# A change to a kernel

A Trainium2 kernel in Tile. Each change is traced through the code before it is run; then its result is given, and at the end why.

## The inputs

From the reference program:

~~~python
D_MODEL = 1024
BATCH = 1
SEQ = 1024
DEPTH = 2
CHUNK = 64
Q_BLOCK = 128
N_MIXERS = 2
N_HEADS = 16
HEAD_DIM = 64
D_ATT = N_HEADS * HEAD_DIM
SSM_GROUP = 16
D_SSM = D_MODEL
N_GROUPS = D_SSM // SSM_GROUP
STATE = 64
_FF_RAW = -(-8 * D_MODEL // 3)
D_FF = -(-_FF_RAW // 256) * 256
N_FOX = (DEPTH + 1) // 2
N_S5 = DEPTH // 2
EPS = 1e-6
DT_MIN = 1e-3
DT_MAX = 1e-1
kernel_name = 'hybrid_fox_s5_sandwich_trunk'
~~~

The reference program's inputs, by name, type and shape:

~~~text
x: float32 [1, 1024, 1024]
fox_w_in: float32 [1, 1024, 4112]
fox_b_f: float32 [1, 16]
fox_q_gain: float32 [1, 64]
fox_k_gain: float32 [1, 64]
fox_w_out: float32 [1, 1024, 1024]
s5_w_in: float32 [1, 1024, 1024]
s5_log_dt: float32 [1, 64]
s5_lam_re: float32 [1, 64, 64]
s5_lam_im: float32 [1, 64, 64]
s5_b_re: float32 [1, 64, 64, 16]
s5_b_im: float32 [1, 64, 64, 16]
s5_c_re: float32 [1, 64, 16, 64]
s5_c_im: float32 [1, 64, 16, 64]
s5_d: float32 [1, 1024]
s5_w_glu: float32 [1, 1024, 1024]
s5_w_out: float32 [1, 1024, 1024]
mix_pre_gain: float32 [2, 1024]
mix_post_gain: float32 [2, 1024]
ffn_pre_gain: float32 [2, 1024]
ffn_post_gain: float32 [2, 1024]
ffn_w_gate: float32 [2, 1024, 2816]
ffn_w_up: float32 [2, 1024, 2816]
ffn_w_down: float32 [2, 2816, 1024]
~~~

## The kernel

This version passes the check below. Parts that the changes do not touch are left out, as marked.

~~~python
import math
from contextlib import ExitStack
import concourse.bass as bass
import concourse.tile as tile
from concourse import mybir
from concourse.masks import make_identity
from concourse._compat import with_exitstack
F32 = mybir.dt.float32
F32R = mybir.dt.float32r
AF = mybir.ActivationFunctionType
ALU = mybir.AluOpType
P = 128
D = 1024
NT = 8
NH = 16
HD = 64
# ... lines 17 to 21 left out
LNEXP = 'natural_log_exp_and_others'
MAGIC = 1.5 * 2.0 ** 23
PROJ = (0, 1)
GP = 0
AX = 1.0
PTB = (2,)
PVB = (3,)
def f32(ap):
    return ap.bitcast(F32)
class Rings:
    def __init__(self, tc, pool, n):
        self.pool, self.n, self.uid, self.r = pool, n, 0, {}
    def set(self, **rings):
        for k, v in rings.items():
            self.r[k] = [list(v), 0]
    def __call__(self, ring, shape=(P, D), dt=F32):
# ... lines 38 to 41 left out
        return self.pool.tile(list(shape), dt, tag=f"p{pg}", name=f"{ring}_{self.uid}")
def weave(*streams):
    st = [[g, 0.0, max(t, 1e-6)] for g, t in streams]
    while st:
        s = min(st, key=lambda e: e[1] / e[2])
        try:
            s[1] += next(s[0])
        except StopIteration:
            st.remove(s)
def run(g):
    for _ in g:
        pass
def chain(*gs):
    for g in gs:
        yield from g
class Trunk:
    def __init__(self, ctx, tc, A, out):
        self.tc, self.nc, self.A, self.out = tc, tc.nc, A, out
# ... lines 60 to 62 left out
        self.hp = mk("hp", 4)
        self.pp = mk("pp", 1)
        self.sm = mk("sm", 4)
        self.psS = mk("psS", 2, space=bass.MemoryType.PSUM)
        self.psb = mk("psb", 1, space=bass.MemoryType.PSUM)
        self.dr = mk("dr", 1, space=bass.MemoryType.DRAM)
        self.uid = 0
        self.R = Rings(tc, self.pp, NPG)
        self.R.set(raw=[0, 1, 2], wh=[3, 4], wl=[5, 6])
        self.B = {}
        c = self.cst
        self.ident = c.tile([P, P], F32, name="ident")
        make_identity(nc, self.ident)
        self.eps = c.tile([P, 1], F32, name="eps")
# ... lines 77 to 82 stand in the diff
        return f"{s}{self.uid}"
    def S(self, name, shape=(P, D)):
        return self.psS.tile(list(shape), F32, tag="S", name=self.nm(name))
    def pb(self, ring, shape=(P, 512)):
        r = self.B.setdefault(ring, [0])
        bank = ring[r[0] % len(ring)]
        r[0] += 1
        return self.psb.tile(list(shape), F32, tag=f"b{bank}", name=self.nm(f"b{bank}_"))
    def small(self, name, shape=(P, 1)):
        return self.sm.tile(list(shape), F32, tag=name, name=self.nm(name))
    def dram(self, name, shape):
        return self.dr.tile(list(shape), F32, tag=name, name=name)
    def bcast(self, v, n, parts=P):
        return bass.AP(tensor=v.tensor, offset=v.offset, ap=[[0, parts], [1, n]])
    def plan(self, *items):
        self.W += items
    def _load(self, i):
        if i < len(self.W) and i == len(self.loaded) and self.W[i][3] in self.done:
            src, shape = self.W[i][:2]
            raw = self.R("raw", shape)
            self.nc.sync.dma_start(raw, src)
            self.loaded.append(raw)
    def _cut(self, i):
        if i < len(self.W) and i == len(self.cut) and self.W[i][4] in self.done:
            self._load(i)
            src, shape, rings = self.W[i][:3]
            raw = self.loaded[i]
            if callable(rings):
                self.cut.append(rings(raw))
            else:
                h, l = self.R(rings[0], shape, F32R), self.R(rings[1], shape, F32R)
                self.split(h, l, raw)
                self.cut.append((h, l))
            self._load(i + 1)
# ... lines 117 to 123 stand in the diff
        for j in range(i, i + 1 + ahead):
            self._cut(j)
        return self.cut[i]
    def cols(self, W, col):
        return (W[:, col:col + P].rearrange("(k p) n -> p k n", p=P), (P, 8, P), ("wh", "wl"), None, None)
    def rows(self, W, row, rings):
        return (W[row:row + P, :], (P, D), rings, None, None)
    def mm3(self, ps, lh, ll, rh, rl, start, stop):
        mm = self.nc.tensor.matmul
        mm(ps, lh, rh, start=start, stop=False)
        mm(ps, lh, rl, start=False, stop=False)
        mm(ps, ll, rh, start=False, stop=stop)
# ... lines 136 to 142 left out
    def new_hT(self):
        return [tuple(self.hp.tile([P, 8, 512], F32R, tag="H", name=self.nm("hT")) for _ in range(2))
                for _ in range(2)]
    def rstd(self, src, junk):
        nc = self.nc
        V = nc.vector
# ... lines 149 to 164 stand in the diff
            ps = self.pb(banks, (P, 4, P))
            for k in range(4):
                nc.tensor.transpose(ps[:, k, :], xn[:, (k0 + k) * P:(k0 + k + 1) * P], self.ident)
            h, l = hl(k0)
            nc.scalar.copy(h, ps)
            nc.vector.tensor_sub(l, ps, f32(h))
    def hT_dst(self, hT, tb):
        h, l = hT[tb // 4]
        c = (tb % 4) * P
        return lambda k0: (h[:, k0:k0 + 4, c:c + P], l[:, k0:k0 + 4, c:c + P])
    def gain(self, ring, v):
        g = self.R(ring)
        self.nc.sync.dma_start(g, self.bcast(v, D))
        return g
    def fox_setup(self):
        nc, A, c = self.nc, self.A, self.cst
# ... lines 181 to 186 left out
        nc.gpsimd.affine_select(out=self.cmask, in_=self.cmask, compare_op=ALU.is_ge, fill=NEG, base=0,
# ... lines 188 to 191 left out
        for nm_, s in (("fox_q_gain", HD ** -0.5), ("fox_k_gain", 1.0)):
            t = c.tile([P, 1], F32, name=nm_ + "c")
            v = A[nm_]
            for i in range(2):
                nc.sync.dma_start(t[i * 64:i * 64 + 64, :],
                                  bass.AP(tensor=v.tensor, offset=v.offset, ap=[[1, HD], [1, 1]]))
            if s != 1.0:
                nc.vector.tensor_scalar_mul(t, t, s)
            self.gcol.append(t)
# ... lines 201 to 243 stand in the diff
        nc.vector.tensor_copy(X[:, 1], ps)
        nc.scalar.copy(Y[:, 0], X[:, 0])
        nc.vector.tensor_sub(Y[:, 1], X[:, 0], f32(Y[:, 0]))
# ... lines 247 to 253 stand in the diff
        nc.scalar.activation(v, p2, AF.Identity, bias=self.meps, scale=-0.5 / HD)
        nc.scalar.activation(Y[:, 0], v, AF.Ln, scale=-2.0)
        nc.scalar.activation(Y[:, 0], r, AF.Exp, scale=-0.5)
        nc.gpsimd.tensor_mul(v, v, r)
        nc.gpsimd.tensor_mul(v, v, r)
        nc.vector.scalar_tensor_tensor(qs, qs, self.gcol[which], r, op0=ALU.mult, op1=ALU.mult)
        nc.vector.scalar_tensor_tensor(qs, v, 1.5, qs, op0=ALU.add, op1=ALU.mult)
        s = slice(hf * 512, hf * 512 + 512)
        qh, ql = st["h"][:, s], st["l"][:, s]
        nc.scalar.copy(qh, qs)
        nc.vector.tensor_sub(ql, qs, f32(qh))
        yield 0.45
    def v_proj(self, w, hT, res, between):
        nc = self.nc
        vt = [self.R("vt", (P, 4, 2, P), F32R) for _ in range(2)]
# ... lines 269 to 282 stand in the diff
                tr(0)
                yield 0.5
            else:
                yield from between
        tr(1)
# ... lines 288 to 307 stand in the diff
            yield from self.qk_norm(0, 0, q)
            yield from self.qk_proj(wk, hT, 0, k)
            yield from self.qk_norm(0, 1, q)
            yield from self.qk_proj(wk, hT, 1, k)
            wv = self.take()
            yield from self.qk_norm(1, 0, k)
        yield from self.v_proj(wv, hT, v, self.qk_norm(1, 1, k))
        res.update(q=(q["h"], q["l"]), k=(k["h"], k["l"]), v=v)
    def gate(self, hp, o, hT, og_d):
        nc = self.nc
        w = self.take()
# ... lines 319 to 325 stand in the diff
        with self.tc.issue_after(a.ins):
            b = nc.scalar.preload_act_table_set(LNEXP)
        nc.vector.tensor_mul(og, o[hp].rearrange("p (a b) -> p b a", b=8), sg.rearrange("p (a b) -> p b a", b=8))
        if hp < 7:
            nc.sync.dma_start(og_d[hp * P:hp * P + P, :], og.rearrange("p a b -> p (a b)"))
        else:
            self.lastk = og
        self.done.add(f"og{hp}" if hp < 7 else "og")
    def attend(self, c, o):
        nc = self.nc
        units = [(h, qb) for h in range(NH) for qb in range(8)]
        An, pt, Pt, pv = {}, {}, {}, {}
        def load_bias(h):
            An[h] = self.R("An")
            nc.sync.dma_start(An[h], self.bcast(self.negc[h:h + 1, :], D))
        def scores(h, qb):
            (qh, ql), (kh, kl) = c[h // 2]["q"], c[h // 2]["k"]
            r = slice(h % 2 * 64, h % 2 * 64 + 64)
            nk = (qb + 1) * P
            qs = slice(qb * P, nk)
            ps = self.S("S")
# ... lines 347 to 351 left out
            nc.vector.tensor_tensor_reduce(out=ps[:, :nk], in0=ps[:, :nk], in1=An[h][:, :nk], op0=ALU.add, op1=ALU.max,
                                           scale=1.0, scalar=-3e38, accum_out=m)
            nc.vector.tensor_scalar_mul(nm, m, -1.0)
            p = Pt[h, qb] = self.R("Pt")
            rs, ri = self.small("rs"), self.small("ri")
            nc.scalar.activation(p[:, :nk], ps[:, :nk], AF.Exp, bias=nm, accum_out=rs)
            nc.vector.reciprocal(ri, rs)
            nc.gpsimd.tensor_scalar(p[:, :nk], p[:, :nk], ri, 1.0, op0=ALU.mult, op1=ALU.mult)
        def transposes(h, qb):
# ... lines 361 to 365 left out
            for g in range(0, qb + 1, 4):
                n = min(4, qb + 1 - g)
                p2 = self.pb(PTB, (P, 4, P))
# ... lines 369 to 374 left out
        def values(h, j):
            h2, vt = h % 2, c[h // 2]["v"]
            if h2 == 0 and j == 0:
                o[h // 2] = self.R("o")
            r = slice(h2 * 64, h2 * 64 + 64)
            if j % 2 == 0:
                pv[h] = self.pb(PVB)
# ... lines 382 to 384 left out
            t = pt.pop((h, j))
            for n_, (kb, i) in enumerate(seq):
                lo = P if kb == last else 0
                nc.tensor.matmul(out[:, lo:], vt[kb // 4][:, kb % 4, h2, :], t[kb // 4][i][:, kb % 4, lo:],
                                 start=(n_ == 0), stop=(n_ == len(seq) - 1))
            if j % 2:
                d = o[h // 2][r, (j // 2) * 512:(j // 2) * 512 + 512]
                nc.scalar.copy(d, pv[h][64 - h2 * 64:128 - h2 * 64])
                nc.vector.tensor_add(d, d, pv[h][r])
        load_bias(0)
        for i in range(len(units) + 3):
            hp = min(i, len(units) - 1) // 16
            if i < len(units):
                h, qb = units[i]
                if qb == 0:
                    yield 0.0, hp
                scores(h, qb)
                if qb == 5 and h + 1 < NH:
                    load_bias(h + 1)
                yield 0.16 * (qb + 1), hp
            if 1 <= i <= len(units):
                h, qb = units[i - 1]
                transposes(h, qb)
                yield 0.11 * (qb + 1), hp
            if i >= 3 and (i - 3) % 2 == 1:
# ... lines 410 to 419 stand in the diff
            while held and held[0][1] <= hp:
                yield held[0][0]
                held.clear()
                for x in att:
# ... lines 424 to 441 stand in the diff
        g1, g2 = self.gain("gn", gpost), self.gain("gn", gpre)
        def after(tb, ps):
            x, y = R("x"), R("y")
            nc.sync.dma_start(x, xload(tb))
            self.norm(ps, g1, y)
            nc.vector.tensor_add(x, x, y)
            nc.sync.dma_start(x_d[:, tb, :], x)
            y = R("y")
            self.norm(x, g2, y)
# ... lines 451 to 463 stand in the diff
        for t, y in pend:
            self.to_fm(y, self.hT_dst(hT, t), (0, 1, 2, 3))
        return hT
    def ffn_plan(self, i, sizes, extra=()):
        A = self.A
        Wg, Wu, Wd = A["ffn_w_gate"][i], A["ffn_w_up"][i], A["ffn_w_down"][i]
        parts, f0 = [], 0
        for n in sizes:
            parts.append(tuple(range(f0, f0 + n)))
            f0 += n
        prev = ()
        for fs in parts + [()]:
            for f in fs[:1]:
                self.plan(self.cols(Wg, f * P), self.cols(Wu, f * P))
            if not fs:
                self.plan(*extra)
            for f in prev:
                self.plan(self.rows(Wd, f * P, ("wdh", "wdl")))
            for f in fs[1:]:
                self.plan(self.cols(Wg, f * P), self.cols(Wu, f * P))
            prev = fs
        return parts
    def ffn(self, parts, hT, finish, hooks={}, extra=0):
        nc, R = self.nc, self.R
        m = [None] * 8
        def gu(f):
            wg = self.take()
            wu = self.take()
            pg, pu = self.S("pg"), self.S("pu")
            s = R("s")
            gh, gl = R("gh", dt=F32R), R("gl", dt=F32R)
            for hf in range(2):
                c = slice(hf * 512, hf * 512 + 512)
                run(self.fm(pg[:, c], wg, hT, hf))
                nc.scalar.activation(s[:, c], pg[:, c], AF.Silu)
                run(self.fm(pu[:, c], wu, hT, hf))
                nc.vector.tensor_mul(s[:, c], s[:, c], pu[:, c])
                nc.scalar.copy(gh[:, c], s[:, c])
                nc.vector.tensor_sub(gl[:, c], s[:, c], f32(gh[:, c]))
            return gh, gl
        def down(fs, g, pi):
            w = [self.take() for f in fs]
            n = len(fs)
            for tb in range(8):
                t = slice(tb * P, tb * P + P)
                if pi == 0:
                    m[tb] = R("m")
                for nh in range(2):
                    c = slice(nh * 512, nh * 512 + 512)
                    ps = self.pb((0, 1, 2, 3))
                    for j in range(n):
                        self.mm3(ps, g[j][0][:, t], g[j][1][:, t], w[j][0][:, c], w[j][1][:, c], j == 0, j == n - 1)
                    if pi == 0:
                        nc.scalar.copy(m[tb][:, c], ps)
                    else:
                        nc.vector.tensor_add(m[tb][:, c], m[tb][:, c], ps)
                if pi == len(parts) - 1:
                    finish(tb, m[tb])
                elif pi == len(parts) - 2 and tb < extra:
                    self.take()
        prev = None
        for pi, fs in enumerate(parts):
            g = [gu(fs[0])]
            if prev is not None:
                down(*prev)
            g += [gu(f) for f in fs[1:]]
            if pi in hooks:
                hooks[pi]()
            prev = (fs, g, pi)
        down(*prev)
    def exp(self, x, out, tmp):
# ... lines 535 to 537 left out
        V.tensor_scalar(n, r, 1.0 / math.log(2.0), MAGIC, op0=ALU.mult, op1=ALU.add)
# ... lines 539 to 541 left out
        V.scalar_tensor_tensor(r, n, -hi, r, op0=ALU.mult, op1=ALU.add)
        V.scalar_tensor_tensor(r, n, hi - math.log(2.0), r, op0=ALU.mult, op1=ALU.add)
        V.tensor_scalar_mul(q, r, 1.0 / 5040)
        for k in (720, 120, 24, 6, 2, 1):
            V.scalar_tensor_tensor(q, q, 1.0 / k, r, op0=ALU.add, op1=ALU.mult)
        V.tensor_scalar(n, n, 127.0, 2.0 ** 23, op0=ALU.add, op1=ALU.mult)
        e = tmp()
        V.tensor_copy(e.bitcast(mybir.dt.int32), n)
        V.scalar_tensor_tensor(q, q, 1.0, e, op0=ALU.add, op1=ALU.mult)
        V.scalar_tensor_tensor(out, x, -87.3, q, op0=ALU.is_ge, op1=ALU.mult)
    def s5_small(self):
        nc, A, c, R = self.nc, self.A, self.cst, self.R
        V = nc.vector
        tt, ts, stt = V.tensor_tensor, V.tensor_scalar, V.scalar_tensor_tensor
        rw = R("s5t0", (32, 8, P))
# ... lines 557 to 568 left out
        ps = self.pb((0, 1, 2, 3), (P, 4, 32))
# ... lines 570 to 605 left out
        nc.scalar.activation(cs, cs, AF.Sin, bias=hpi, scale=-1.0)
        pw = R("pw", (P, 2, 9, 32))
        Pre, Pim = pw[:, 0], pw[:, 1]
        R1, R2 = R("R1", (P, 2, 16, 32)), R("R2", (P, 2, 8, 32))
# ... lines 610 to 617 left out
        kk = R("s5t2", (P, 2, 16, 32))
        def powers(X, top):
            n = 1
            while n < top:
                c_ = min(n, top - n)
                self.cmul(X[:, 0, n + 1:n + 1 + c_], X[:, 1, n + 1:n + 1 + c_], X[:, 0, 1:1 + c_], X[:, 1, 1:1 + c_],
                          X[:, 0, n:n + 1].to_broadcast([P, c_, 32]), X[:, 1, n:n + 1].to_broadcast([P, c_, 32]),
                          kk[:, 0, :c_], kk[:, 1, :c_])
                n += c_
        powers(pw, 8)
        powers(R1, 15)
        powers(R2, 7)
# ... lines 630 to 632 left out
        tt(u1, lre, lre, op=ALU.mult)
        tt(u2, lim, lim, op=ALU.mult)
# ... lines 635 to 637 left out
        for o, (a1, b1, a2, b2), op in ((0, (nre, lre, ai, lim), ALU.add), (1, (ai, lre, nre, lim), ALU.subtract)):
            tt(u2, a1, b1, op=ALU.mult)
            tt(u3, a2, b2, op=ALU.mult)
            tt(u2, u2, u3, op=op)
            tt(z[:, o], u2, u1, op=ALU.mult)
        self.pw, self.R1, self.R2 = pw, R1, R2
    def cmul(self, ore, oim, xr, xi, yr, yi, k1, k2):
        tt = self.nc.vector.tensor_tensor
        tt(k1, xr, yr, op=ALU.mult)
        tt(k2, xi, yi, op=ALU.mult)
        tt(ore, k1, k2, op=ALU.subtract)
        tt(k1, xr, yi, op=ALU.mult)
        tt(k2, xi, yr, op=ALU.mult)
        tt(oim, k1, k2, op=ALU.add)
    def s5_bc(self):
        nc, A, R = self.nc, self.A, self.R
        braw, craw, kk = R("s5u0", (P, 2, 32, 16)), R("s5u1", (P, 2, 4, P)), R("s5u2", (P, 2, 32, 16))
        for i, k in enumerate(("s5_b_re", "s5_b_im")):
            nc.sync.dma_start(braw[:, i], A[k][0].rearrange("(a b) p c -> (b p) a c", b=2))
        for i, k in enumerate(("s5_c_re", "s5_c_im")):
            for q in range(4):
                for j in range(8):
                    nc.sync.dma_start(craw[j * 16:j * 16 + 16, i, q].rearrange("c (b p) -> c b p", b=2),
                                      A[k][0][q * 16 + 2 * j:q * 16 + 2 * j + 2].rearrange("b c p -> c b p"))
        nc.vector.tensor_scalar_mul(braw[:, 1], braw[:, 1], -1.0)
        self.bb, self.cc = R("bb", (P, 2, 32, 16)), R("cc", (P, 2, 32, 16))
        zr, zi = (self.z[:, i, :, None].to_broadcast([P, 32, 16]) for i in range(2))
        self.cmul(self.bb[:, 0], self.bb[:, 1], braw[:, 0], braw[:, 1], zr, zi, kk[:, 0], kk[:, 1])
        for i in range(2):
            ps = self.pb((0, 1, 2, 3), (P, 4, P))
            for q in range(4):
                nc.tensor.transpose(ps[:, q], craw[:, i, q], self.ident)
            nc.scalar.copy(self.cc[:, i], ps.rearrange("p q (a c) -> p (q a) c", c=16))
    def s5_tables(self, ch):
        nc, R = self.nc, self.R
        V, G = nc.vector, nc.gpsimd
        pr = slice(4 * ch, 4 * ch + 4)
        sh = (P, 4, 8, 16)
        def pwr(i, o):
            return self.pw[:, i, o:o + 8, pr].rearrange("p n a -> p a n")[:, :, :, None].to_broadcast(sh)
        def coef(X, i):
            return X[:, i, pr, None, :].to_broadcast(sh)
        def prod(eng, out, x1, y1, x2, y2, op, k):
            eng.tensor_tensor(out, x1, y1, op=ALU.mult)
            eng.tensor_tensor(k, x2, y2, op=ALU.mult)
            eng.tensor_tensor(out, out, k, op=op)
        cp, kg = R("cp", (P, 2, 4, 8, 16)), R("kg", (P, 2, 4, 8, 16))
        prod(G, cp[:, 0], coef(self.cc, 0), pwr(0, 0), coef(self.cc, 1), pwr(1, 0), ALU.add, kg[:, 0])
        prod(G, cp[:, 1], coef(self.cc, 1), pwr(0, 0), coef(self.cc, 0), pwr(1, 0), ALU.subtract, kg[:, 1])
        bp, kv = R("bp", (P, 2, 4, 8, 16)), R("k", (P, 2, 4, 8, 16))
        prod(V, bp[:, 0], coef(self.bb, 0), pwr(0, 1), coef(self.bb, 1), pwr(1, 1), ALU.subtract, kv[:, 0])
        prod(V, bp[:, 1], coef(self.bb, 0), pwr(1, 1), coef(self.bb, 1), pwr(0, 1), ALU.add, kv[:, 1])
        yield 0.1
        ps = self.S("psT", (P, 4, 2, P))
        for q in range(4):
            for i in range(2):
                nc.tensor.transpose(ps[:, q, i], bp[:, i, q].rearrange("p j c -> p (j c)"), self.ident)
        T = R("T", (P, 4, 2, P))
        nc.scalar.copy(T, ps)
        yield 0.9
        dd = self.cst.tile([16, 8, 16], F32, tag="dd", name=self.nm("dd"))
        v = self.A["s5_d"][0]
        nc.sync.dma_start(dd.rearrange("p a b -> p (a b)"),
                          bass.AP(tensor=v.tensor, offset=v.offset + ch * P, ap=[[0, 16], [1, P]]))
        V.tensor_mul(dd, dd, self.ident[0:16, None, 0:16].to_broadcast([16, 8, 16]))
        KT = R("bp", (16, 4, 2, P))
        for gi in range(2):
            pk = self.pb((2, 3), (P, 4, P))
            r = slice(gi * 64, gi * 64 + 64)
# ... lines 707 to 714 left out
        M = R("M", (P, 8, P))
# ... lines 716 to 719 left out
        rot = R("rot", sh[:1] + (2,) + sh[1:])
# ... lines 721 to 724 left out
        kg = R("kg", (P, 2, 4, 8, 16))
# ... lines 726 to 729 left out
    def s5_states(self, ch):
        nc, R = self.nc, self.R
        V = nc.vector
        cp, T, M, rot = self.tab[ch]
        cs, sn = rot[:, 0], rot[:, 1]
        ps = self.S("psu", (P, 8, P))
# ... lines 736 to 747 left out
        Z, k = R("Z", (P, 2, 4, P)), R("k", (P, 2, 4, P))
# ... lines 749 to 758 left out
        S = R("S5", (P, 2, 4, P))
# ... lines 760 to 766 left out
        V.tensor_add(S[:, 1, :, b_], S[:, 1, :, b_], Z[:, 1, :, a])
        self.st[ch] = u, S
        yield 0.1
    def s5_out(self, ch, yT):
        nc, R = self.nc, self.R
        cp, T, M, rot = self.tab[ch]
        u, S = self.st[ch]
        Y = R("Y", (P, 8, P))
        for gi in range(2):
            py = self.pb((2, 3), (P, 4, P))
            r = slice(gi * 64, gi * 64 + 64)
            for q in range(4):
                nc.tensor.matmul(py[:, q], u[:, 2 * q + gi], M[:, 2 * q + gi], start=True, stop=False)
                for i in range(2):
                    nc.tensor.matmul(py[:, q], S[r, i, q], cp[r, i, q].rearrange("p t c -> p (t c)"),
                                     start=False, stop=(i == 1))
            nc.scalar.activation(Y.rearrange("p t (q g c) -> p g q t c", g=2, c=16)[:, gi],
# ... lines 784 to 786 left out
        ps = self.S("psY", (P, 8, P))
        for t in range(8):
            nc.tensor.transpose(ps[:, t], Y[:, t], self.ident)
        for hf in range(2):
            h, l = yT[hf]
            src = ps[:, hf * 4:hf * 4 + 4].rearrange("p a b -> p (a b)")
            nc.scalar.copy(h[:, ch], src)
            nc.vector.tensor_sub(l[:, ch], src, f32(h[:, ch]))
        yield 0.9
    def s5_w_in_cut(self, k):
        def cut(raw):
            if k == 0:
                self.wi5 = self.new_hT()
            for hf in range(2):
                h, l = self.wi5[hf]
                s = raw[:, hf * 512:hf * 512 + 512]
                self.nc.scalar.copy(h[:, k], s)
                self.nc.vector.tensor_sub(l[:, k], s, f32(h[:, k]))
        return cut
    def s5_in(self, tb, y):
        nc = self.nc
        h, l = self.R("ih", (P, 8, P), F32R), self.R("il", (P, 8, P), F32R)
        self.to_fm(y, lambda k0: (h[:, k0:k0 + 4], l[:, k0:k0 + 4]), (0, 1, 2, 3))
        pu = self.S("psU", (P, 2, 512))
        for hf in range(2):
            wh, wl = self.wi5[hf]
            for k in range(8):
                self.mm3(pu[:, hf], h[:, k], l[:, k], wh[:, k], wl[:, k], k == 0, k == 7)
            for c in range(4):
                (nc.scalar.copy if c % 2 else nc.vector.tensor_copy)(
                    self.U[4 * hf + c][:, :, 7 - tb], pu[:, hf, c * P:c * P + P].rearrange("p (g c) -> p g c", c=16))
    def s5_mix(self):
        yT = self.new_hT()
        run(self.s5_states(0))
        for ch in range(8):
            fill = []
            if ch + 1 < 8:
                fill.append(self.s5_states(ch + 1))
            if ch + 2 < 8:
                fill.append(self.s5_tables(ch + 2))
            weave((chain(*fill), 10.0), (self.s5_out(ch, yT), 6.3))
        return yT
    def glu(self, yT, gs_d):
        nc, R = self.nc, self.R
        self.wo_pre = []
        for f in range(8):
            w = self.take()
            gt = R("gt" if f < 7 else "gtk")
            if f >= 1:
                self.wo_pre.append(self.take())
            for hf in range(2):
                s = slice(hf * 512, hf * 512 + 512)
                ps = self.pb((0, 1, 2, 3))
                run(self.fm(ps, w, yT, hf))
# ... lines 841 to 845 left out
            if f < 7:
                nc.sync.dma_start(gs_d[f * P:f * P + P, :], gt)
# ... lines 848 to 851 left out
        self.done.add("gs")
@with_exitstack
def trunk(ctx: ExitStack, tc: tile.TileContext, A, out):
    T = Trunk(ctx, tc, A, out)
    nc, R = T.nc, T.R
    rg = lambda a, b: list(range(a, b))
    Wi = A["fox_w_in"][0]
    og_d = T.dram("og_d", [D, D])
    gs_d = T.dram("gs_d", [D, D])
    x1_d, x2_d, x3_d = (T.dram(f"x{i}_d", [P, 8, D]) for i in (1, 2, 3))
    def wo(W, k):
        return T.rows(W, k * P, ("woh", "wol"))
    def act_plan(src, name):
        def cut(tb):
            def f(raw):
                h, l = R("wh", (P, 8, P), F32R), R("wl", (P, 8, P), F32R)
                T.split(h[:, 0:7], l[:, 0:7], raw)
# ... lines 869 to 876 stand in the diff
        it = [[T.cols(Wi, j * D + (hp + 1) * P) for j in range(3)]] if hp < 7 else []
        if hp:
# ... lines 879 to 924 stand in the diff
    gp = []
    pend, ins = [], []
    def s5_step(tb=None):
        if tb is None or len(pend) > 2:
            T.s5_in(*pend.pop(0))
    def fin0(tb, m):
        if not gp:
            gp.append(T.gain("s", A["ffn_post_gain"][0]))
            gp.append(T.gain("s", A["mix_pre_gain"][1]))
            T.U = [R("U", (P, 8, 8, 16)) for _ in range(8)]
        x, y = R("fx"), R("fy")
        nc.sync.dma_start(x, x1_d[:, tb, :])
        rr = T.rstd(m, y)
        nc.vector.scalar_tensor_tensor(m, m, rr, gp[0], op0=ALU.mult, op1=ALU.mult)
        nc.vector.tensor_add(x, x, m)
        nc.sync.dma_start(x2_d[:, tb, :], x)
        T.norm(x, gp[1], y)
        pend.append((tb, y))
        s5_step(tb)
    T.ffn(parts0, hT, fin0, {4: T.s5_small}, 8)
    T.s5_bc()
    T.tab, T.st = {}, {}
    s5_step()
    s5_step()
    run(T.s5_tables(0))
    run(T.s5_tables(1))
    yT = T.s5_mix()
    T.glu(yT, gs_d)
    R.set(**OUTR)
    hT = T.out_proj(lambda tb: x2_d[:, tb, :], A["mix_post_gain"][1], A["ffn_pre_gain"][1], x3_d)
    R.set(**FFNR)
    R.set(gh=[7, 8, 9, 29], gl=[10, 11, 12, 30], wdh=[13, 14, 15, 31], wdl=[16, 17, 18, 32])
    gp1 = []
    def fin1(tb, m):
        if not gp1:
            R.set(x=[3, 4], y=[5, 6])
            gp1.append(T.gain("s", A["ffn_post_gain"][1]))
        x, y = R("x"), R("y")
        nc.sync.dma_start(x, x3_d[:, tb, :])
        T.norm(m, gp1[0], y)
        nc.vector.tensor_add(x, x, y)
        nc.sync.dma_start(orr[:, tb, :], x)
    T.ffn(parts1, hT, fin1)
_INS = ['x', 'fox_w_in', 'fox_b_f', 'fox_q_gain', 'fox_k_gain', 'fox_w_out', 's5_w_in', 's5_log_dt', 's5_lam_re',
        's5_lam_im', 's5_b_re', 's5_b_im', 's5_c_re', 's5_c_im', 's5_d', 's5_w_glu', 's5_w_out', 'mix_pre_gain',
        'mix_post_gain', 'ffn_pre_gain', 'ffn_post_gain', 'ffn_w_gate', 'ffn_w_up', 'ffn_w_down']
_OUTS = [((1, 1024, 1024), 'float32')]
def kernel(**inputs):
# ... lines 973 to 975 left out
    from concourse import mybir as _mybir
    from concourse.bass_utils import run_bass_kernel_spmd as _run
# ... lines 978 to 984 left out
    for i, (shape, dtype) in enumerate(_OUTS):
        dt = _mybir.dt.from_np(_np.dtype(dtype))
        outs.append(nc.dram_tensor(f"out_{i}_dram", shape, dt, kind="ExternalOutput").ap())
# ... lines 988 to 991 left out
~~~

## The check

Each version is built for the chip and then run in the instruction-level simulator with its race detector on. The run must end, and the outputs must be finite and agree with the reference within bounds. A version can fail by a data race, a semaphore race, a deadlock, NaN or inf, wrong values, a read of memory that it has not written, or a refusal by the build. The simulator fills memory that was never written with NaN and refuses most reads of bytes that still belong to an earlier tile. Tile gives a tile its slot at its first write; tiles of one tag take their slots in the order in which the code first writes them, while other ready work may be reordered; a deadlock over slots is found when the kernel is built.

## Change 1, to the kernel above

~~~diff
--- before.py
+++ after.py
@@ -77,6 +77,7 @@
         nc.vector.memset(self.eps, EPS)
         self.one = c.tile([P, 1], F32, name="one")
         nc.vector.memset(self.one, 1.0)
+        self.lsub, self.proj = nc.vector, PROJ
         self.W, self.loaded, self.cut, self.taken, self.done = [], [], [], 0, {None}
     def nm(self, s):
         self.uid += 1
@@ -117,7 +118,7 @@
             self._load(i + 2)
     def split(self, h, l, src):
         self.nc.scalar.copy(h, src)
-        self.nc.vector.tensor_sub(l, src, f32(h))
+        self.lsub.tensor_sub(l, src, f32(h))
     def take(self, ahead=1):
         i = self.taken
         self.taken += 1
@@ -149,16 +150,21 @@
         ss = self.small("ss")
         nc.scalar.activation(junk, src, AF.Square, accum_out=ss)
         rt = self.small("rt")
-        nc.scalar.activation(rt, ss, AF.Sqrt, bias=self.eps, scale=1.0 / D)
+        self.sqrt = nc.scalar.activation(rt, ss, AF.Sqrt, bias=self.eps, scale=1.0 / D)
         v, t, rr = self.small("vv"), self.small("tt"), self.small("rr")
         V.tensor_scalar(v, ss, -0.5 / D, -0.5 * EPS, op0=ALU.mult, op1=ALU.add)
         V.reciprocal(rr, rt)
         V.scalar_tensor_tensor(t, rr, v, rr, op0=ALU.mult, op1=ALU.mult)
         V.scalar_tensor_tensor(rr, t, 1.5, rr, op0=ALU.add, op1=ALU.mult)
         return rr
-    def norm(self, src, gain, out):
+    def norm(self, src, gain, out, pool=False):
+        nc = self.nc
         rr = self.rstd(src, out)
-        self.nc.vector.scalar_tensor_tensor(out, src, rr, gain, op0=ALU.mult, op1=ALU.mult)
+        if pool:
+            nc.gpsimd.tensor_mul(out, src, gain)
+            self.poolop = nc.gpsimd.tensor_scalar(out, out, rr, 1.0, op0=ALU.mult, op1=ALU.mult)
+        else:
+            nc.vector.scalar_tensor_tensor(out, src, rr, gain, op0=ALU.mult, op1=ALU.mult)
     def to_fm(self, xn, hl, banks):
         nc = self.nc
         for k0 in (0, 4):
@@ -201,43 +207,46 @@
         self.bf = c.tile([NH, 1], F32, name="bf")
         v = A["fox_b_f"]
         nc.sync.dma_start(self.bf, bass.AP(tensor=v.tensor, offset=v.offset, ap=[[1, NH], [1, 1]]))
-        self.wf = self.R("wf", (P, 8, NH))
-        nc.sync.dma_start(self.wf, A["fox_w_in"][0][:, 4 * D:4 * D + NH].rearrange("(k p) n -> p k n", p=P))
+        self.wf = self.R("wf", (P, 8, 64), F32R)
+        raw = f32(self.wf[:, :, 48:64])
+        nc.sync.dma_start(raw, A["fox_w_in"][0][:, 4 * D:4 * D + NH].rearrange("(k p) n -> p k n", p=P))
+        nc.gpsimd.memset(f32(self.wf[:, :, NH:32]), 0.0)
+        nc.gpsimd.tensor_copy(self.wf[:, :, 0:NH], raw)
+        nc.gpsimd.tensor_sub(self.wf[:, :, 32:48], raw, f32(self.wf[:, :, 0:NH]))
         self.negc = self.dram("negc", [NH, D])
-    def forget(self, hT):
+    def forget_logits(self, hT):
         nc, R = self.nc, self.R
-        wfs = R("pt", (P, 8, 48), F32R)
-        nc.vector.memset(f32(wfs), 0.0)
-        nc.scalar.copy(wfs[:, :, 0:NH], self.wf)
-        nc.vector.tensor_sub(wfs[:, :, 32:48], self.wf, f32(wfs[:, :, 0:NH]))
-        z = R("Pt", (NH, D))
-        t1 = R("Pt", (NH, D))
+        wfs = self.wf
+        z, t1, ones = (R("fg", (NH, D)) for _ in range(3))
+        nc.gpsimd.memset(ones, 1.0)
         for hf in range(2):
-            ps = self.pb(PROJ)
+            ps = self.pb(self.proj)
             h, l = hT[hf]
             for k in range(8):
                 if k == 7:
                     for k2 in range(8):
                         nc.tensor.matmul(ps[0:NH], wfs[:, k2, 0:NH], l[:, k2, :], start=False, stop=False)
-                nc.tensor.matmul(ps[0:48], wfs[:, k, :], h[:, k, :], start=(k == 0), stop=(k == 7))
+                nc.tensor.matmul(ps[0:48], wfs[:, k, 0:48], h[:, k, :], start=(k == 0), stop=(k == 7))
             s = slice(hf * 512, hf * 512 + 512)
             nc.scalar.copy(t1[:, s], ps[32:48])
             nc.vector.scalar_tensor_tensor(z[:, s], ps[0:NH], self.bf, t1[:, s], op0=ALU.add, op1=ALU.add)
             yield 3.4
+        self.fgt = z, t1, ones
+    def forget_sum(self):
+        nc = self.nc
+        z, t1, ones = self.fgt
         nc.scalar.activation(t1, z, AF.Abs)
         nc.scalar.activation(t1, t1, AF.Exp, scale=-1.0)
         nc.scalar.activation(t1, t1, AF.Ln, bias=self.one[0:NH])
         nc.vector.tensor_scalar_mul(z, z, -1.0)
         nc.vector.scalar_tensor_tensor(t1, z, 0.0, t1, op0=ALU.max, op1=ALU.add)
-        ones = R("o", (NH, D))
-        nc.vector.memset(ones, 1.0)
         nc.vector.tensor_tensor_scan(z, ones, t1, 0.0, op0=ALU.mult, op1=ALU.add)
         nc.sync.dma_start(self.negc, z)
     def qk_proj(self, w, hT, hf, st):
         nc = self.nc
         if "h" not in st:
             st["h"], st["l"] = self.R("qk", dt=F32R), self.R("qk", dt=F32R)
-        ps = self.pb(PROJ)
+        ps = self.pb(self.proj)
         yield from self.fm(ps, w, hT, hf)
         X, Y = st[hf] = self.R("pt", (P, 2, 512)), self.R("pt", (P, 2, 512), F32R)
         nc.scalar.activation(X[:, 0], ps, AF.Square)
@@ -247,7 +256,7 @@
     def qk_norm(self, which, hf, st):
         nc = self.nc
         X, Y = st[hf]
-        p2 = self.pb(PROJ)
+        p2 = self.pb(self.proj)
         nc.tensor.matmul(p2, self.bones, Y[:, 0], start=True, stop=False)
         nc.tensor.matmul(p2, self.bones, Y[:, 1], start=False, stop=True)
         v, qs, r = X[:, 0], X[:, 1], f32(Y[:, 0])
@@ -269,14 +278,14 @@
         vf = self.R("pt")
         res += vt
         def tr(hf):
-            p2 = self.pb(PROJ, (P, 4, 2, HD))
+            p2 = self.pb(self.proj, (P, 4, 2, HD))
             for i in range(4):
                 tb = hf * 4 + i
                 nc.tensor.transpose(p2[:, i].rearrange("p a b -> p (a b)"), vf[:, tb * P:tb * P + P], self.ident)
             nc.scalar.copy(vt[hf][:, :, :, 0:HD], p2)
             nc.vector.tensor_sub(vt[hf][:, :, :, HD:P], p2, f32(vt[hf][:, :, :, 0:HD]))
         for hf in range(2):
-            ps = self.pb(PROJ)
+            ps = self.pb(self.proj)
             yield from self.fm(ps, w, hT, hf)
             nc.scalar.copy(vf[:, hf * 512:hf * 512 + 512], ps)
             if hf:
@@ -288,20 +297,26 @@
         yield 0.5
     def qkv(self, hT, res, first=False):
         q, k, v = {}, {}, []
-        wq = self.take()
         if first:
-            wk = self.take()
+            self.lsub = self.nc.gpsimd
+            with self.tc.issue_after(self.poolop.ins):
+                wq, wk = self.take(), self.take(0)
+            self.lsub = self.nc.vector
             yield from self.qk_proj(wq, hT, 0, q)
             yield from self.qk_proj(wk, hT, 0, k)
-            self.nc.scalar.preload_act_table_set(LNEXP)
+            yield from self.forget_logits(hT)
+            yield from self.qk_proj(wq, hT, 1, q)
+            self.proj = (0, 1, 2, 3)
+            with self.tc.issue_after(self.sqrt.ins):
+                self.nc.scalar.preload_act_table_set(LNEXP)
+            self.forget_sum()
             yield from self.qk_norm(0, 0, q)
-            yield from self.qk_proj(wq, hT, 1, q)
+            yield from self.qk_proj(wk, hT, 1, k)
+            wv = self.take()
             yield from self.qk_norm(1, 0, k)
-            yield from self.qk_proj(wk, hT, 1, k)
             yield from self.qk_norm(0, 1, q)
-            wv = self.take()
-            yield from self.forget(hT)
         else:
+            wq = self.take()
             yield from self.qk_proj(wq, hT, 0, q)
             yield from self.qk_proj(wq, hT, 1, q)
             wk = self.take()
@@ -319,7 +334,7 @@
         sg = self.R("pt")
         og = self.R("pt" if hp < 7 else "ogk", (P, 8, P))
         for hf in range(2):
-            ps = self.pb(PROJ)
+            ps = self.pb(self.proj)
             yield from self.fm(ps, w, hT, hf)
             nc.scalar.copy(sg[:, hf * 512:hf * 512 + 512], ps)
         a = nc.scalar.activation(sg, sg, AF.Sigmoid)
@@ -410,10 +425,12 @@
                 h, qb = units[i - 3]
                 values(h, qb // 2)
                 yield 0.22 * (qb + 1), hp
-    def fox(self, hT, og_d, begin):
+    def fox(self, hT, og_d, begin, outr):
         c = [{} for _ in range(8)]
         o = [None] * 8
         weave((self.qkv(hT, c[0], first=True), 11.0), (begin, 4.0))
+        self.proj = PROJ
+        self.R.set(pt=list(range(25, 29)))
         att = self.attend(c, o)
         held = [next(att)]
         def until(hp):
@@ -424,18 +441,22 @@
                     held.append(x)
                     break
         for hp in range(8):
-            fill = [] if hp == 7 else [self.qkv(hT, c[hp + 1])]
+            if hp == 7:
+                self.R.set(**outr)
+            fill = [self.pre_out(4)] if hp == 7 else [self.qkv(hT, c[hp + 1])]
             if hp:
                 fill.insert(GP, self.gate(hp - 1, o, hT, og_d))
             weave((until(hp), 28.5 * AX), (chain(*fill), 34.0 * (hp < 7) + 10.4 * (hp > 0)))
-        self.wo_pre = [self.take(), self.take()]
-        g = self.gate(7, o, hT, og_d)
-        next(g)
-        self.wo_pre += [self.take() for _ in range(6)]
-        run(g)
+        run(self.gate(7, o, hT, og_d))
+    def pre_out(self, n):
+        self.wo_pre = []
+        for _ in range(n):
+            self.wo_pre.append(self.take())
+            yield 2.0
     def out_proj(self, xload, gpost, gpre, x_d):
         nc, R = self.nc, self.R
         ws = self.wo_pre
+        act = self.take()
         while len(ws) < 8:
             ws.append(self.take())
         hT = self.new_hT()
@@ -451,13 +472,12 @@
             return y
         pend = []
         for tb in range(8):
-            sh, sl = self.take()
+            sh, sl = act if tb == 0 else self.take()
             ps = self.S("pso")
-            for nh in range(2):
-                c = slice(nh * 512, nh * 512 + 512)
-                for k in range(8):
+            for k in range(8):
+                for c in (slice(0, 512), slice(512, 1024)):
                     self.mm3(ps[:, c], sh[:, k, :], sl[:, k, :], ws[k][0][:, c], ws[k][1][:, c], k == 0, k == 7)
-                if nh == 0 and pend:
+                if k == 3 and pend:
                     t, y = pend.pop(0)
                     self.to_fm(y, self.hT_dst(hT, t), (0, 1, 2, 3))
             pend.append((tb, after(tb, ps)))
@@ -869,8 +889,8 @@
                 T.split(h[:, 7], l[:, 7], T.lastk[:, tb])
                 return h, l
             return f
-        T.plan(*((src[0:7 * P, tb * P:tb * P + P].rearrange("(k p) n -> p k n", p=P), (P, 7, P), cut(tb), name + "6",
-                  name) for tb in range(8)))
+        return [(src[0:7 * P, tb * P:tb * P + P].rearrange("(k p) n -> p k n", p=P), (P, 7, P), cut(tb), name + "6",
+                  name) for tb in range(8)]
     for hp in range(8):
         if hp == 0:
             T.plan(*(T.cols(Wi, j * D) for j in range(3)))
@@ -879,46 +899,50 @@
             it.insert(GP, [T.cols(Wi, 3 * D + (hp - 1) * P)])
         for x in it:
             T.plan(*x)
-    T.plan(wo(A["fox_w_out"][0], 0), wo(A["fox_w_out"][0], 1), T.cols(Wi, 3 * D + 7 * P))
-    T.plan(*(wo(A["fox_w_out"][0], k) for k in range(2, 8)))
-    act_plan(og_d, "og")
+    act = act_plan(og_d, "og")
+    wos = [wo(A["fox_w_out"][0], k) for k in range(8)]
+    T.plan(*wos[:4], T.cols(Wi, 3 * D + 7 * P), act[0], *wos[4:], *act[1:])
     parts0 = T.ffn_plan(0, [1] + [2] * 10 + [1],
                         [T.rows(A["s5_w_in"][0], k * P, T.s5_w_in_cut(k)) for k in range(8)])
     for f in range(8):
         T.plan(T.cols(A["s5_w_glu"][0], f * P))
         if f >= 1:
             T.plan(wo(A["s5_w_out"][0], f - 1))
-    T.plan(wo(A["s5_w_out"][0], 7))
-    act_plan(gs_d, "gs")
+    act = act_plan(gs_d, "gs")
+    T.plan(act[0], wo(A["s5_w_out"][0], 7), *act[1:])
     parts1 = T.ffn_plan(1, [2] * 9 + [4])
     OUTR = dict(woh=rg(7, 15), wol=rg(15, 23), x=[23, 24], y=[25, 26, 27], gn=[28, 29, 30])
     FFNR = dict(gh=rg(7, 10), gl=rg(10, 13), wdh=rg(13, 16), wdl=rg(16, 19), m=rg(19, 27), s=[27, 28])
+    OUT0 = dict(woh=[7, 9, 15, 29, 11, 13, 17, 19], wol=[8, 10, 16, 33, 12, 14, 18, 20], x=[23, 24], y=[25, 26, 27],
+                gn=[21, 22], ogk=[32])
     R.set(**FFNR)
-    R.set(**OUTR)
     R.set(pw=[29], R1=[30], R2=[31], s5t0=[34], s5t1=[32], s5t2=[33], fx=[32], fy=[33, 34, 19], ih=[20, 22], il=[21, 23],
           U=[8, 9, 11, 12, 14, 15, 17, 18], bb=[24], cc=[25], kg=[28], s5u0=[27], s5u1=[28], s5u2=[32],
           cp=[7, 10], T=[13, 20], M=[16, 21], rot=[19, 22], bp=[32], u=[23, 8], Z=[33], k=[34], S5=[26, 9], Y=[27],
           gt=[31, 32], sg5=[33], gtk=[34])
-    R.set(qk=rg(7, 15), vt=rg(15, 19), pth=rg(19, 22), ptl=rg(22, 25), pt=rg(25, 29), An=[29, 30], Pt=[31, 32], o=[33, 34], ogk=[31],
-          x=[7, 8, 9, 10], y=[11, 12, 13], gn=[33], wf=[34])
+    R.set(qk=rg(7, 15), vt=rg(15, 19), pth=rg(19, 22), ptl=rg(22, 25), pt=rg(25, 29) + [23, 24], An=[29, 30], Pt=[31, 32],
+          o=[33, 34], x=[15, 16, 17, 18, 22, 13], y=[11, 12, 14], gn=[33], wf=[34], fg=[19, 20, 21])
     x0 = A["x"][0]
     hT = T.new_hT()
-    g0 = T.gain("gn", A["mix_pre_gain"][0])
+    g0 = []
     def first_norm(tbs, banks):
         for tb in tbs:
-            x, y = R("x"), R("y")
-            nc.sync.dma_start(x, x0[tb * P:tb * P + P, :])
-            T.norm(x, g0, y)
-            T.to_fm(y, T.hT_dst(hT, tb), banks)
+            T.norm(xs[tb], g0[0], ys[tb], tb % 2 == 1)
+            T.to_fm(ys[tb], T.hT_dst(hT, tb), banks)
             yield 1.0
-    for _ in first_norm(range(0, 4), (0, 1, 2, 3)):
-        if len(T.loaded) == 0:
+    xs, ys = {}, {}
+    for tb in range(8):
+        xs[tb], ys[tb] = R("x"), R("y")
+        nc.sync.dma_start(xs[tb], x0[tb * P:tb * P + P, :])
+        if tb == 0:
+            g0.append(T.gain("gn", A["mix_pre_gain"][0]))
+        if tb == 3:
             T._load(0)
             T._load(1)
     T.fox_setup()
-    T.fox(hT, og_d, first_norm(range(4, 8), (2, 3)))
+    run(first_norm(range(0, 4), (0, 1, 2, 3)))
+    T.fox(hT, og_d, first_norm(range(4, 8), (2, 3)), OUT0)
     xr = x0.rearrange("(p b) d -> p b d", b=8)
-    R.set(**OUTR)
     hT = T.out_proj(lambda tb: xr[:, tb, :], A["mix_post_gain"][0], A["ffn_pre_gain"][0], x1_d)
     R.set(**FFNR)
     orr = out[0].rearrange("(p b) d -> p b d", b=8)
~~~

### Trace

1. The diff, in order.
   - `__init__`: adds `self.lsub` and `self.proj`. `split` subtracts on `self.lsub`.
   - `rstd` keeps `self.sqrt`. `norm` gains a gpsimd path and `self.poolop`.
   - `fox_setup`/`forget`: `wf` becomes a (P, 8, 64) F32R tile on p34. `forget` splits into `forget_logits` and `forget_sum`, with ring `fg` on p19 to p21.
   - `qk_proj`, `qk_norm`, `v_proj`, `gate`: PSUM banks come from `self.proj`.
   - `qkv(first)`: a new place for wv's take and two `issue_after` blocks.
   - `fox`: takes `outr`, resets `pt`, sets OUT0 at hp 7, and adds `pre_out(4)`.
   - `out_proj`: takes `act` first and runs its loop with k outermost.
   - `act_plan` returns a list. Both plans now place act[0] before the last `wo` items.
   - Rings: OUT0 is added, two `R.set(**OUTR)` are removed, and `x`, `y`, `pt` change.
   - The first norm issues all eight loads up front.

2. `norm(pool=True)` uses `tensor_mul` and `tensor_scalar` on gpsimd. Operands `src`, `gain`, `out`, `rr` are pool tiles in SBUF, so the PSUM ban does not apply. `poolop` is read in `qkv(first)`; `run(first_norm(range(0, 4), ...))` has by then executed tb 1 and 3 with `tb % 2 == 1`. `self.sqrt` is set there too. Closed.

3. `wf`: columns 48:64 come from the DMA, 0:16 from the copy, 16:32 from the memset, 32:48 from the subtract. Matmuls read `0:NH` and `0:48`, so every byte read is written. `z` is written over both halves before `self.fgt` is used, and `ones` by the memset. `forget_sum` has no `yield`, so the plain call executes it. In `forget_logits`, k=0 starts the group on 48 partitions, the `l` matmuls add onto 16 of them, and k=7 stops it. Closed for reads of unwritten bytes and for the group.

4. Could eight up-front x loads block on six slots? Ring x is [15,16,17,18,22,13]; xs[6] takes p15 and waits for norm 0's reads of xs[0]. Norm 0 needs xs[0] and g0, whose load follows xs[0]. Neither depends on xs[6]. The `ys` tiles get slots only at their first write inside norm, so p11, p12, p14 cycle with `to_fm`. `vt` on p15 to p18 is first written after the x tiles and waits only for norms. Closed.

5. Plan against takes, layer 0. The plan ends gate 6, wo0 to wo3, gate 7, act0, wo4 to wo7, act1 to act7. Takes: gate 6 in the hp 7 chain, four in `pre_out`, gate 7, `act = self.take()`, four while `len(ws) < 8`, then seven acts. They match. Taking gate 7 looks ahead to act0, but "og" is not yet in `done`, so it is not cut early.

6. Slots in layer 0 under OUT0: wo0 to wo3 use p7/p8, p9/p10, p15/p16, p29/p33. With four qk tiles per head pair, hp 6 held p7 to p10 and hp 7 holds p11 to p14. The vt of hp 6 was p15, p16. p29 waits for An[14] and p33 for o[6], read by gate 6, which precedes `pre_out`. wo4 to wo7 come after attention. Each wait points at work that needs no later wo tile. Closed.

7. Plan against takes, layer 1. The plan is glu0, glu1, wo0, glu2, wo1, ..., glu7, wo6, act0, wo7, act1... `glu` takes seven wo tiles, `out_proj` takes act0 and wo7, then the rest. The order matches. The remaining question is which ring the wo tiles draw from.

8. Ring state on entry to `glu`. The startup `R.set(**OUTR)` and the one after `T.fox` are removed. `OUT0` was set at hp 7. Afterwards come `R.set(**FFNR)`, whose keys are gh, gl, wdh, wdl, m and s, and no set of `woh` until the one after `T.glu(yT, gs_d)`. So `glu` still draws from woh=[7,9,15,29,11,13,17,19] and wol=[8,10,16,33,12,14,18,20]. Layer 0 drew exactly eight of each, so a full turn is complete. The body of `Rings.__call__` is partly left out, but a cyclic draw over the list and counter is what `[list(v), 0]` shows.

9. Layer 1 tiles therefore are wo0 p7/p8, wo1 p9/p10, wo2 p15/p16, wo3 p29/p33, wo4 p11/p12, wo5 p13/p14, wo6 p17/p18. They stay live until `out_proj` has read them for tb 7.

10. Is wo7 still cut inside `glu`? The last take there is wo6, looking ahead one item. That item is now act0, whose cut needs "gs" in `done`; `self.done.add("gs")` is the last line of `glu`. `_cut` also requires `i == len(self.cut)`, so wo7 cannot be cut past act0. It is cut only in `out_proj`, by `act = self.take()` and its look-ahead.

11. Before that, `R.set(**OUTR)` has run, and `set` stores `[list(v), 0]`, which restarts the counter. With woh=rg(7, 15) and wol=rg(15, 23), wo7 takes p7 for h and p15 for l. By step 9, p7 is wo0's h and p15 is wo2's h. Pool `pp` is `mk("pp", 1)`; the helper's body is unseen, but the 1 reads as one slot per tag.

12. Following that: the `split` write of wo7's h waits for wo0's h to be released, which follows its last read, the tb=7 matmul at k=0. At tb=0, k=7 reads `ws[7]`, so tile `pso` 0 cannot finish. `self.psS = mk("psS", 2, ...)` gives two S slots, so tb=2's `pso` needs tb=0's evacuation. Hence tb=7, k=0 cannot run before tb=0, k=7. The write waits on tb=7 and tb=7 waits on the write. No reordering removes this cycle.

13. A second place: ring `sg5=[33]` is set for the glu, and wo3's l is on p33 from f=4, when taking glu4 looks ahead to wo3. The lines that use `sg5` are left out, so only the clash of numbers is stated: any later `sg5` tile in `glu` would wait for wo3's l, whose readers wait for the finished gate output. Step 12 does not need it.

14. Would the clash instead show as stale data? Tile makes the later tile wait for the release of the earlier one, so the readers of wo0 keep their bytes and the wait never ends. The slot cycle appears when scheduling, before any simulated value.

15. Other places: in `out_proj` the two column halves write different banks, each starting at k=0 and stopping at k=7, so interleaving them keeps both groups whole. act1's slot in `wh` differs from act0's, and act2 is cut after tb 0's matmuls are emitted. `self.proj = (0, 1, 2, 3)` shares bank tags with `first_norm`'s (2, 3) in code order. No fault there.

16. Weighing: layer 0 slots and plan orders hold. The layer 1 output projection has a certain slot cycle, because moving act0 ahead of wo7 pushes wo7's cut past the ring reset, while the removed `R.set(**OUTR)` leaves the first seven on OUT0's numbers. The p33 clash, if its unseen lines use it, is the same kind. The forecast is a deadlock over slots found at the build.

Verdict before the run: it deadlocks (chance of passing: 4 in 100).

### Result

The version deadlocked.

~~~text
DeadlockException: Deadlock detected!
Tile x_1217_15766 (needed by I-15768, InstDMACopy from kernel.py::466) is waiting for a slot of tag 'p24' of pool 'pp' (bufs=1); all of that tag's slots are held by x_1205_15564.
Tile x_1211_15665 (needed by I-15667, InstDMACopy from kernel.py::466) is waiting for a slot of tag 'p23' of pool 'pp' (bufs=1); all of that tag's slots are held by x_1199_15463.
Tile gn_1198_15412 (needed by I-15413, InstDMACopy from kernel.py::183) is waiting for a slot of tag 'p29' of pool 'pp' (bufs=1); all of that tag's slots are held by woh_1155_15103.
Tile gt_1176_15253 (needed by I-15285, InstTensorTensor from kernel.py::864) is waiting for a slot of tag 'p31' of pool 'pp' (bufs=1); all of that tag's slots are held by gt_1158_15109.
Tile sg5_1162_15141 (needed by I-15142, InstActivation from kernel.py::862) is waiting for a slot of tag 'p33' of pool 'pp' (bufs=1); all of that tag's slots are held by wol_1156_15104.
Tile b0_1590_15258 (needed by I-15259, InstMatmult from kernel.py::134) is waiting for a slot of tag 'b0' of pool 'psb' (bufs=1); all of that tag's slots are held by b0_1586_15116.
Tile b1_1591_15287 (needed by I-15288, InstMatmult from kernel.py::134) is waiting for a slot of tag 'b1' of pool 'psb' (bufs=1); all of that tag's slots are held by b1_1587_15145.
Tile b2_1592_15326 (needed by I-15327, InstMatmult from kernel.py::134) is waiting for a slot of tag 'b2' of pool 'psb' (bufs=1); all of that tag's slots are held by b2_1588_15188.
Tile b3_1593_15355 (needed by I-15356, InstMatmult from kernel.py::134) is waiting for a slot of tag 'b3' of pool 'psb' (bufs=1); all of that tag's slots are held by b3_1589_15217.
Tile woh_1191_15392 (needed by I-15394, InstTensorCopy from kernel.py::120) is waiting for a slot of tag 'p7' of pool 'pp' (bufs=1); all of that tag's slots are held by woh_1128_14887.
If the tiles on a line above must be live at the same time, raise bufs= for their tag or give some of them another tag.
[cut]
~~~

## Why change 1 failed

Another version passed the same check. Against the failing version (the hunks that bear on the fault; 8 others are left out):

~~~diff
--- before.py
+++ after.py
@@ -947,34 +952,32 @@
     R.set(**FFNR)
     orr = out[0].rearrange("(p b) d -> p b d", b=8)
     gp = []
-    pend, ins = [], []
-    def s5_step(tb=None):
-        if tb is None or len(pend) > 2:
-            T.s5_in(*pend.pop(0))
+    ys = []
     def fin0(tb, m):
         if not gp:
             gp.append(T.gain("s", A["ffn_post_gain"][0]))
             gp.append(T.gain("s", A["mix_pre_gain"][1]))
-            T.U = [R("U", (P, 8, 8, 16)) for _ in range(8)]
-        x, y = R("fx"), R("fy")
+        x = R("fx")
         nc.sync.dma_start(x, x1_d[:, tb, :])
-        rr = T.rstd(m, y)
+        rr = T.rstd(m, R("fj"))
         nc.vector.scalar_tensor_tensor(m, m, rr, gp[0], op0=ALU.mult, op1=ALU.mult)
         nc.vector.tensor_add(x, x, m)
         nc.sync.dma_start(x2_d[:, tb, :], x)
-        T.norm(x, gp[1], y)
-        pend.append((tb, y))
-        s5_step(tb)
+        T.norm(x, gp[1], m)
+        ys.append(m)
     T.ffn(parts0, hT, fin0, {4: T.s5_small}, 8)
-    T.s5_bc()
+    T.U = [R("U", (P, 8, 8, 16)) for _ in range(8)]
     T.tab, T.st = {}, {}
-    s5_step()
-    s5_step()
-    run(T.s5_tables(0))
-    run(T.s5_tables(1))
+    R.set(raw=[0, 1])
+    for tb in range(8):
+        T.s5_in(tb, ys[tb])
+        if tb == 3:
+            T.s5_bc()
+        if tb in (5, 7):
+            run(T.s5_tables(int(tb == 7 and 5 < 7)))
     yT = T.s5_mix()
+    R.set(raw=[0, 1, 2], **OUTR)
     T.glu(yT, gs_d)
-    R.set(**OUTR)
     hT = T.out_proj(lambda tb: x2_d[:, tb, :], A["mix_post_gain"][1], A["ffn_pre_gain"][1], x3_d)
     R.set(**FFNR)
     R.set(gh=[7, 8, 9, 29], gl=[10, 11, 12, 30], wdh=[13, 14, 15, 31], wdl=[16, 17, 18, 32])
~~~

`glu` in the failing version still draws its output-projection weights from OUT0. The change removes the startup `R.set(**OUTR)` and the one after `T.fox`. `FFNR` has no `woh` or `wol` key, so eight layer 0 draws bring the ring back to its start. Layer 1's wo3 gets p29 and p33.

When `glu` takes the f=4 weight, its look-ahead cuts wo3, and `sg5=[33]` then wants p33: "Tile sg5_1162_15141 ... held by wol_1156_15104". wo3 is released only by `out_proj`'s matmuls. These need act0, which waits for the gate rows of "gs", whose f=4 row needs sg5. That cycle stops `glu`; the gt_1176 and b0 to b3 lines are likely its queue behind it.

Two more cycles are listed. wo7, now planned after act[0], is cut after the late `R.set(**OUTR)` restarted the ring, so woh_1191 wants p7, held by woh_1128. gn_1198 wants p29, held by wo3's woh_1155.

The deciding rule, one slot per tag, comes from the message ("bufs=1").

`R.set(raw=[0, 1, 2], **OUTR)` before `T.glu` and the loss of the later set cure it: the eight pairs take p7 to p22 in one turn, clear of 28 to 33. In the passing kernel OUTR was already in force, and wo7 preceded the act items, so `glu` itself cut it.

On a chip. The build stops while the instructions are being ordered, so no program exists and nothing reaches a chip.

The trace in hindsight. The forecast was right. Step 8 found what puts wo3 on p29 and p33: no set of `woh` lies between OUT0 and `glu`. The forecast itself rested on steps 10 to 12, whose p7 cycle would hold under OUTR too, since both lists start at p7. Recounted, the p7 cycle of steps 9 to 12 holds, and the message prints it (woh_1191 on p7, held by woh_1128). 

Step 13 rested on left-out `sg5` lines; the result settles it. That wait is a real cycle, and in program order it comes before the one on p7. The p29 wait of the second `gn` tile on wo3's half was not named. Step 8's cyclic draw was assumed from `[list(v), 0]`, and step 11's one slot per tag from an unseen helper; the message's "bufs=1" and the p7 line agree with both. The passing version lacks step 13's clash, since OUTR never uses p33.

To carry over. When a change removes a ring reset or gives one phase its own slot list, trace which list each later phase draws from, and whether a tile planned later is cut after the next reset restarts the ring. Compare those slots with every other ring used while the tiles stay live.
